# A change to a kernel

A Trainium2 kernel in raw Bass. Each change is traced through the code before it is run; then its result is given, and at the end why.

## The inputs

From the reference program:

~~~python
D_MODEL = 2048
BATCH = 1
SEQ = 256
DEPTH = 4
N_MIXERS = 3
ROPE_THETA = 10000.0
EPS = 1e-6
NEG = -1e30
DA_QK_DIM = 128
DA_V_DIM = 2 * DA_QK_DIM
DA_HEADS = D_MODEL // DA_V_DIM
DA_WIDTH = DA_HEADS * DA_V_DIM
DA_QBLOCK = 128
DA_IN = 2 * DA_HEADS * DA_QK_DIM * 2 + DA_WIDTH + DA_WIDTH
SW_HEAD_DIM = 64
SW_Q_HEADS = D_MODEL // SW_HEAD_DIM
SW_KV_HEADS = SW_Q_HEADS // 8
SW_GROUP = SW_Q_HEADS // SW_KV_HEADS
SW_WIDTH = SW_Q_HEADS * SW_HEAD_DIM
WINDOW = 128
SW_IN = SW_WIDTH + 2 * SW_KV_HEADS * SW_HEAD_DIM + SW_WIDTH
ML_HEADS = 8
ML_V_DIM = D_MODEL // ML_HEADS
ML_QK_DIM = ML_V_DIM // 2
ML_WIDTH = ML_HEADS * ML_V_DIM
ML_CHUNK = 64
ML_IN = 2 * ML_HEADS * ML_QK_DIM + ML_WIDTH + ML_WIDTH + 2 * ML_HEADS + ML_WIDTH
N_A = (DEPTH + 2) // 3
N_B = (DEPTH + 1) // 3
N_C = DEPTH // 3
kernel_name = "hybrid_diffattn_swa_sink_mlstm_gated"
_drawn_inputs = setup_inputs
def setup_inputs(seed: int = 0) -> dict:
    key = jax.random.key(seed)
    ks = jax.random.split(key, 16)
    f32 = jnp.float32
    nrm = lambda k, shape, s: jax.random.normal(k, shape, f32) * s
    x = jax.random.normal(ks[0], (BATCH, SEQ, D_MODEL), f32)
    positions = jnp.broadcast_to(jnp.arange(SEQ, dtype=jnp.int32), (BATCH, SEQ))
    norm_g = 1.0 + nrm(ks[1], (DEPTH, D_MODEL), 0.02)
    final_g = 1.0 + nrm(ks[2], (D_MODEL,), 0.02)
    da_w_in = nrm(ks[3], (N_A, D_MODEL, DA_IN), D_MODEL ** -0.5)
    da_w_out = nrm(ks[4], (N_A, DA_WIDTH, D_MODEL), DA_WIDTH ** -0.5)
    da_lambda = nrm(ks[5], (N_A, 4, DA_QK_DIM), 0.1)
    da_subln_g = 1.0 + nrm(ks[6], (N_A, DA_V_DIM), 0.02)
    sw_w_in = nrm(ks[7], (N_B, D_MODEL, SW_IN), D_MODEL ** -0.5)
    sw_w_out = nrm(ks[8], (N_B, SW_WIDTH, D_MODEL), SW_WIDTH ** -0.5)
    sw_sinks = nrm(ks[9], (N_B, SW_Q_HEADS), 0.5)
    ml_w_in = nrm(ks[10], (N_C, D_MODEL, ML_IN), D_MODEL ** -0.5)
    ib = nrm(ks[11], (N_C, ML_HEADS), 0.1)
    fb = 3.0 + nrm(ks[12], (N_C, ML_HEADS), 0.5)
    ml_b_gates = jnp.concatenate([ib, fb], axis=-1)
    ml_w_out = nrm(ks[13], (N_C, ML_WIDTH, D_MODEL), ML_WIDTH ** -0.5)
    ml_norm_g = 1.0 + nrm(ks[14], (N_C, ML_V_DIM), 0.02)
    return {"x": x, "positions": positions, "norm_g": norm_g, "final_g": final_g,
            "da_w_in": da_w_in, "da_w_out": da_w_out, "da_lambda": da_lambda, "da_subln_g": da_subln_g,
            "sw_w_in": sw_w_in, "sw_w_out": sw_w_out, "sw_sinks": sw_sinks,
            "ml_w_in": ml_w_in, "ml_b_gates": ml_b_gates, "ml_w_out": ml_w_out, "ml_norm_g": ml_norm_g}
def setup_inputs(seed=0):
    import zlib
    import numpy as np
    out = dict(_drawn_inputs(seed))
    spreads = {}
    factors = {'final_g': 2.766, 'da_subln_g': 4.482, 'sw_sinks': 5.723, 'ml_norm_g': 8.0}
    for name, (base, spread) in spreads.items():
        noise = np.random.default_rng([zlib.crc32(name.encode()), seed]).standard_normal(out[name].shape)
        drawn = base * np.exp(spread * noise) if base else spread * noise
        out[name] = __import__('jax').numpy.asarray(drawn.astype(out[name].dtype))
    for name, factor in factors.items():
        out[name] = (out[name] * factor).astype(out[name].dtype)
    return out
~~~

## The kernel

This version passes the check below. Parts that the changes do not touch are left out, as marked.

~~~python
import math
from contextlib import ExitStack
import numpy as np
import concourse.bass as bass
from concourse import mybir
P = 128
F32 = mybir.dt.float32
F32R = mybir.dt.float32r
I32 = mybir.dt.int32
ALU = mybir.AluOpType
ACT = mybir.ActivationFunctionType
AX_X = mybir.AxisListType.X
D = 2048
S = 256
T = S // P
KC = D // P
JW = 512
PAIRS = KC // 2
RING = 8
# ... lines 20 to 25 left out
LAYERS = [("da", 0), ("sw", 0), ("ml", 0), ("da", 1)]
NL = len(LAYERS)
HEAD_JOBS = {"da": 0, "sw": 1, "ml": 0}
ITER_JOBS = {"da": 4, "sw": 2, "ml": 4}
ITER_EMPTIED_BY = {"da": ["act", "act", "dve", "dve"], "sw": ["act", "dve"], "ml": ["act", "dve", "act", "dve"]}
OUT_JOBS = D // JW
# ... lines 32 to 38 stand in the diff
SW = dict(kv_evac=3, sink_set=10, v_stage=14, k_T=5, k_hi=9, k_lo=(10, 13), q_evac=11, q_T=11, q_hi=(15, 16), q_lo=(15, 15, 17, 18),
          score=12, softmax=16, p_T=14, p_copy=18, pv=(17, 19, 21, 23), o_sum=(22, 24, 26, 28),
          sink=(20, 24), den=(22, 25), g_tanh=19, gate=20, g_scale=(23, 26), g_T=(22, 24),
          o_gate=(26, 28), o_hi=(27, 29), o_lo=(29, 30))
ML = dict(qk_evac=11, qk_T=15, qk_copy=19, score=(17, 18), decay=(18, 19), weigh=(21, 22),
# ... lines 44 to 51 stand in the diff
    "x_sq":      ((0, 0, 8), (0, 0, 8), (0, 0, 8), (0, 0, 8)),
    "roped":     ((0, 0, 0), (0, 4, 0), (2, 2, 0), (0, 0, 0)),
    "k_hi":      ((0, 0, 0), (0, 0, 0), (4, 0, 0), (0, 0, 0)),
    "sink_set":  ((0, 0, 0), (0, 0, 0), (0, 1, 0), (0, 0, 0)),
    "v_staged":  ((0, 0, 0), (0, 0, 0), (0, 1, 0), (0, 0, 0)),
    "split_hi":  ((0, 0, 0), (0, 0, 0), (0, 4, 0), (0, 0, 0)),
    "split_lo":  ((0, 0, 0), (0, 0, 0), (0, 2, 0), (0, 0, 0)),
    "neg_max":   ((0, 0, 0), (0, 4, 0), (0, 8, 0), (0, 0, 0)),
    "qk_hi":     ((0, 0, 0), (0, 4, 0), (0, 0, 0), (0, 2, 0)),
    "v_hi":      ((0, 0, 0), (0, 2, 0), (0, 1, 0), (0, 2, 0)),
# ... lines 62 to 67 stand in the diff
    "ot_lo":     ((0, 0, 0), (0, 2, 0), (0, 0, 0), (0, 2, 0)),
    "ot_done":   ((0, 0, 0), (0, 0, 0), (0, 2, 0), (0, 0, 0)),
    "p_whole":   ((0, 0, 0), (0, 0, 0), (0, 0, 0), (0, 2, 0)),
# ... lines 71 to 81 left out
KINDS = ("start", "da", "sw", "ml")
def _bases():
    kinds = ["start"] + [k for k, _ in LAYERS]
    out = {}
    for name, by_kind in COUNTS.items():
        at, n = {}, 0
        for l, kind in enumerate(kinds):
            at[l - 1] = n
            head, per, tail = by_kind[KINDS.index(kind)]
# ... lines 91 to 98 left out
def in_iter(l, name, i, n):
    head, per, _ = _counts(l, name)
    return i * per + (BASE[name][l] + head + n)
def in_out(l, name, n):
    head, per, _ = _counts(l, name)
    return BASE[name][l] + head + per * ITERS + n
def _jobs():
    first, loop, out, by = [], [], [], []
    for kind, _ in LAYERS:
# ... lines 108 to 114 left out
JOB0, LOOP0, OUT0, EMPTIED_BY = _jobs()
# ... lines 116 to 132 left out
        self.at, self.per = self.n, per
# ... lines 134 to 142 left out
class Place:
    def __init__(self, l, phase, i, idx):
        self.l, self.kind, self.phase, self.i, self.idx = l, LAYERS[l][0], phase, i, idx
        self.period = PAIRS * ITER_JOBS[self.kind]
        self.first = isinstance(i, int)
        self.start = l == 0 and phase == "iter" and self.first
    def due(self, when):
        if self.phase == "iter" and when == self.idx:
            return self.i
        if self.phase == "iter" and when == self.idx + self.period and not self.first:
            return self.i - 1
        if self.phase == "out" and when == self.idx + self.period:
            return ITERS - 1
# ... lines 156 to 164 stand in the diff
    for p in range(PAIRS * HEAD_JOBS[kind]):
        pair(Place(l, "head", None, p), JOB0[l], 0, 0, p)
    for j in range(nj):
        for p in range(PAIRS):
            pair(Place(l, "iter", 0, j * PAIRS + p), LOOP0[l] + j, 0, j, p)
    with eng.Fori(1, ITERS) as i:
        if own:
            own.enter(i, OWN_STEPS[who, kind])
        for j in range(nj):
            for p in range(PAIRS):
                pair(Place(l, "iter", i, j * PAIRS + p), LOOP0[l] + j, i, j, p)
# ... lines 176 to 180 left out
def build(nc, x, positions, norm_g, final_g, da_w_in, da_w_out, da_lambda, da_subln_g, sw_w_in, sw_w_out,
          sw_sinks, ml_w_in, ml_b_gates, ml_w_out, ml_norm_g, freqs, out):
    ctx = ExitStack()
    with ctx:
# ... lines 185 to 188 left out
        xres = sb("xres", [P, T, D])
        xt_hi, xt_lo = sb("xt_hi", [P, KC, S], F32R), sb("xt_lo", [P, KC, S], F32R)
# ... lines 191 to 195 left out
        qs, gs = (sb(n, [P, T, JW]) for n in ("qs", "gs"))
# ... lines 197 to 203 left out
        th = sb("th", [P, T, JW])
        scr = sb("scr", [P, 8, BLK])
        scr_flat = scr[:].rearrange("p a b -> p (a b)")
# ... lines 207 to 217 left out
        gcol = sb("gcol", [P, NL * KC + 6])
# ... lines 219 to 265 left out
        th_rows = th[:].rearrange("p t (c n) -> p (t c) n", c=2)
        def q_part(hi, b, a):
            at = 64 * (a if hi else 1 - a)
            return q_split[at:at + 64].rearrange("p (b c a) n -> p b a c n", b=2, a=2)[:, b, a]
# ... lines 270 to 273 left out
        vs_row, gs_row = scr_flat[0:8], gs[0:8].rearrange("p t n -> p (t n)")
        o_blocks = scr_flat[:, 4 * BLK:4 * BLK + T * JW].rearrange("p (t j n) -> p t j n", t=T, j=4)
        o_dram = nc.dram_tensor("o_turning", (P, T * JW), F32, kind="Internal").ap()
# ... lines 277 to 282 stand in the diff
        gate_rows = th[0:32, 0, 0:S]
        def bank(name):
            return ctx.enter_context(nc.psum_tensor(name, [P, 512], F32))
# ... lines 286 to 290 left out
        raw_full = [sem(f"raw_full{s}") for s in range(PAIRS)]
        raw_half = [sem(f"raw_half{s}") for s in range(PAIRS)]
# ... lines 293 to 296 left out
        full = {n: sem(n + "_full") for n in ("tp_0", "tp_1", "sc_0", "sc_1")}
        free = {n: sem(n + "_free") for n in ("tp_0", "tp_1", "sc_0", "sc_1")}
        sig = {n: sem(n) for n in COUNTS if n not in full}
# ... lines 300 to 305 left out
        x_in = [None] + [sem(f"x_in{n}") for n in range(1, OUT_JOBS)]
# ... lines 307 to 311 left out
        def wait_emptied(eng, l, j, i=0):
            who, value = emptied(l, j, i)
            eng.wait_ge(act_emptied if who == "act" else dve_emptied, value)
        def scale_col(l, c2):
# ... lines 316 to 321 stand in the diff
                cols = slice(JW * n, JW * n + JW)
                sp.dma_start(xres[:, :, cols], x[0, :, cols].rearrange("(t p) n -> p t n", p=P)).then_inc(x_in[n], 16)
            def load_first(w):
                for p in range(PAIRS):
# ... lines 326 to 331 left out
                    if p == 0:
                        sp.dma_start(raw[:, 0, :], rows_of[:, 0]).then_inc(first_in, 16)
                        load_x0(1)
                        sp.dma_start(raw[:, 1, :], rows_of[:, 1]).then_inc(raw_full[0], 16)
                        continue
                    sp.dma_start(raw[:, 2 * s:2 * s + 2, :], rows_of).then_inc(raw_full[s], 16)
            def load_x0(c):
                cols = slice(S * c, S * c + S)
                sp.dma_start(xres[:, :, cols], x[0, :, cols].rearrange("(t p) n -> p t n", p=P)).then_inc(x0_in[c], 16)
            load_x0(0)
            def load_small():
                def small(dst, src):
                    sp.dma_start(dst, src).then_inc(small_in, 16)
# ... lines 345 to 351 left out
            def move_o(l, i, idx):
                at = idx + PAIRS * ITER_JOBS[LAYERS[l][0]]
                if LAYERS[l][0] == "sw":
                    return
                if at == DA["o_write"]:
                    sp.wait_ge(sig["o_turned"], in_iter(l, "o_turned", i, 1))
                    for b in range(4):
                        sp.dma_start(o_rows[:, :, :, b, :], o_blocks[32 * b:32 * b + 32]).then_inc(sig["o_written"], 16)
# ... lines 360 to 365 stand in the diff
                    s = q % PAIRS
                    sp.wait_ge(pairs_done, PAIRS * (OUT0[l] - 1) + q + 1)
# ... lines 368 to 373 stand in the diff
            def load(w, col, J, pair_of=0, also=None):
                for p in range(PAIRS):
                    s = p
                    sp.wait_ge(pairs_done, PAIRS * J + p + 1 - PAIRS)
                    rows_of = w[P * 2 * p:P * 2 * p + 2 * P, :].rearrange("(k p) n -> p k n", p=P)
                    if pair_of:
                        half = JW // 2
                        for a, arrived in enumerate((raw_half, raw_full)):
                            sp.dma_start(raw[:, 2 * s:2 * s + 2, half * a:half * a + half],
                                         rows_of[:, :, bass.ds(col + pair_of * a, half)]).then_inc(arrived[s], 16)
                    else:
                        sp.dma_start(raw[:, 2 * s:2 * s + 2, :], rows_of[:, :, bass.ds(col, JW)])\
                          .then_inc(raw_full[s], 16)
                    if also:
                        also(p)
            for l, (kind, n) in enumerate(LAYERS):
                w_in = {"da": da_w_in, "sw": sw_w_in, "ml": ml_w_in}[kind][n]
                w_out = {"da": da_w_out, "sw": sw_w_out, "ml": ml_w_out}[kind][n]
# ... lines 392 to 414 stand in the diff
                load_out(w_out, l)
            for t in range(T):
                rows_t = slice(P * t, P * t + P)
                sp.wait_ge(y_ready, 3 * t + 1)
                sp.dma_start(out[0, rows_t, 0:JW], xres[:, t, 0:JW]).then_inc(stored, 16)
                sp.wait_ge(y_act, 2 * t + 1)
                sp.dma_start(out[0, rows_t, JW:2 * JW], xres[:, t, JW:2 * JW]).then_inc(stored, 16)
                sp.wait_ge(y_ready, 3 * t + 3)
                sp.dma_start(out[0, rows_t, 3 * JW:], qs[:, t, :]).then_inc(stored, 16)
            sp.wait_ge(stored, 16 * 4 * T)
        @block.gpsimd
        def _(pool):
# ... lines 427 to 454 left out
            for l in range(NL):
                pool.wait_ge(x_summed, l + 1)
                inverse_root(rstd[:], x_ms[:], x_sum[:], D).then_inc(rstd_ready, 1)
# ... lines 458 to 477 left out
            for t in range(T):
                pool.wait_ge(x_summed, NL + t + 1)
                pool.tensor_tensor(rstd[:, t:t + 1], x_ms[:, t:t + 1], half_pow[:, 0:1], ALU.pow).then_inc(rstd_ready, 1)
        @block.scalar
        def _(act):
# ... lines 483 to 487 left out
            def start_up(idx):
# ... lines 489 to 502 left out
                if idx == 30:
                    act.wait_ge(wg_in, 16)
                    act.activation(wg_hi, wg_raw[:], ACT.Copy).then_inc(tables, 1)
            def turned_hi(dst, b, name, index, cols):
                act.wait_ge(full[name], index + 1)
                for c2 in range(2):
                    src = tp[b][:, S * c2:S * c2 + S]
                    col = cols[c2]
                    act.activation(dst(2 * b + c2), src, ACT.Copy, scale=1.0 if col is None else col)\
                       .then_inc(sig["t_hi"], 1)
            def x_square(l, n, t):
                if l >= 0 or n or t:
                    act.wait_ge(sig["x_sq"], in_out(l, "x_sq", 2 * n + t))
# ... lines 516 to 518 left out
                act.activation(junk_x[:], xres[:, t, JW * n:JW * n + JW], ACT.Square,
                               accum_out=x_ss[:, t, n:n + 1]).then_inc(sig["x_sq"], 1)
            def x_squares(l, n):
                for t in range(T):
                    x_square(l, n, t)
# ... lines 524 to 535 stand in the diff
            act.wait_ge(free["sc_1"], 1)
            x_half_turned_hi(-1, 0, 0)
            def evac(l, J, i, b, dst, heads=None):
                act.wait_ge(pairs_done, PAIRS * (J + 1))
                act.wait_ge(rstd_ready, 2 * l + 2)
                for t in range(T):
# ... lines 542 to 544 left out
                    act.activation(dst[:, t], src, ACT.Copy, scale=rstd[:, t:t + 1]).then_inc(act_emptied, 1)
            def v_evac(l, J, i, b, dst, heads=None):
                act.wait_ge(pairs_done, PAIRS * (J + 1))
                act.wait_ge(rstd_ready, 2 * l + 2)
                for t in range(T):
# ... lines 550 to 552 left out
                    act.activation(dst[:, t], src, ACT.Copy, scale=rstd[:, t:t + 1]).then_inc(sig["v_hi"], 1)
            def tanh_half(l, J, i, b, dst):
                act.wait_ge(pairs_done, PAIRS * (J + 1))
# ... lines 556 to 560 left out
            def take(dst, name, b_ap, index):
                act.wait_ge(full[name], index + 1)
                act.activation(dst, b_ap, ACT.Copy).then_inc(free[name], 1)
            def exps(l, i, m, slot):
                scale = (128 if LAYERS[l][0] == "da" else 64) ** -0.5
                act.wait_ge(sig["neg_max"], in_iter(l, "neg_max", i, m + 1))
                for t in range(T):
                    cols = slice(0, P) if t == 0 else slice(P, BLK)
                    act.activation(scr[:, slot, cols], scr[:, slot, cols], ACT.Exp, bias=neg_max_t[:, slot, t:t + 1],
                                   scale=scale, accum_out=exp_sum[:, slot, t:t + 1]).then_inc(sig["exp_done"], 1)
            def squares(l, i, h, scale=None):
                ml = LAYERS[l][0] == "ml"
                act.wait_ge(full[f"sc_{h}"], in_iter(l, f"sc_{h}", i, 2 if ml else 3))
                if ml:
                    act.wait_ge(full[f"tp_{h}"], in_iter(l, f"tp_{h}", i, 2))
                for t in range(T):
# ... lines 577 to 579 left out
                    act.activation(junk_o[:], ml_values(h, t)[:, 0:S] if ml else sc[h][:, S * t:S * t + S], ACT.Square,
                                   scale=1.0 if scale is None else scale(h, t),
                                   accum_out=o_ss[:, h, t:t + 1]).then_inc(sig["ssq_done"], 1)
            def o_turned_hi(l, i):
                act.wait_ge(sig["o_moved"], in_iter(l, "o_moved", i, 16))
                for c in range(4):
                    dst = ot_hi[:, bass.ds(4 * i + c, 1), :].rearrange("p a (j n) -> p (a j) n", n=32)
                    act.activation(dst, o_chunk(c), ACT.Copy, scale=scale_col(l, c % 2)).then_inc(sig["t_hi"], 1)
            def side_da(w, l):
# ... lines 589 to 593 left out
                if (i := w.due(DA["q_copy"])) is not None:
                    for b in range(2):
                        act.wait_ge(full[f"tp_{b}"], in_iter(l, f"tp_{b}", i, 1))
                        act.activation(q1_hi[:, 2 * b:2 * b + 2, :], turned(b)[:, :, P:S], ACT.Copy).then_inc(sig["qk_hi"], 1)
                if (i := w.due(DA["k_evac"])) is not None:
                    evac(l, job(i, 1), i, 1 - par, ks)
                if (i := w.due(DA["k_copy"])) is not None:
                    for b in range(2):
                        act.wait_ge(full[f"tp_{b}"], in_iter(l, f"tp_{b}", i, 2))
                        act.activation(kT_hi[:, 2 * b:2 * b + 2, :], turned(b), ACT.Copy).then_inc(sig["qk_hi"], 1)
# ... lines 604 to 608 left out
                for h in range(2):
                    if (i := w.due(DA["p_copy"][h])) is not None:
                        act.wait_ge(full[f"tp_{h}"], in_iter(l, f"tp_{h}", i, 3))
                        act.activation(p_hi[:, h, :], tp[h][:, 0:BLK], ACT.Copy).then_inc(sig["p_hi"], 1)
# ... lines 613 to 619 left out
            def side_sw(w, l):
# ... lines 621 to 639 left out
                for h in range(8):
                    if (i := w.due(SW["softmax"] + h)) is not None:
                        exps(l, i, h, h)
                    if (i := w.due(SW["p_copy"] + h)) is not None:
# ... lines 644 to 647 left out
                        act.activation(sw_p_hi[g % 2][:, b, :], tp[b][:, 0:BLK], ACT.Copy).then_inc(sig["p_hi"], 1)
# ... lines 649 to 657 left out
            def side_sw_first(w, l):
# ... lines 659 to 665 left out
                for b in range(2):
                    if (i := w.due(SW["o_hi"][b])) is not None:
                        act.wait_ge(free[f"tp_{b}"], in_iter(l, f"tp_{b}", i, 6))
                        act.activation(ot_hi[:, bass.ds(4 * i + 2 * b, 2), :], th_rows[:, 2 * b:2 * b + 2, :], ACT.Copy)\
                           .then_inc(sig["t_hi"], 1)
            to_view = scr_flat[:, 4 * BLK:4 * BLK + T * JW].rearrange("p (t n) -> p t n", t=T)
            def side_ml(w, l):
# ... lines 673 to 675 left out
                if w.phase == "iter" and w.first:
# ... lines 677 to 688 left out
                    if w.idx == 17:
                        act.wait_ge(full["tp_1"], in_head(l, "tp_1", 3))
                        act.activation(exp_nm[:], tp[1][:, 0:16].rearrange("p (t h) -> p t h", t=T), ACT.Exp, scale=-1.0)\
                           .then_inc(free["tp_1"], 1)
# ... lines 693 to 698 left out
                if (i := w.due(ML["qk_copy"])) is not None:
                    act.wait_ge(full["tp_0"], in_iter(l, "tp_0", i, 1))
                    act.activation(ml_q_hi[:, 0:2, :], turned(0), ACT.Copy).then_inc(sig["qk_hi"], 1)
                    act.wait_ge(full["tp_1"], in_iter(l, "tp_1", i, 1))
                    act.activation(ml_k0_hi[:, 0:2, :], turned(1)[:, :, 0:P], ACT.Copy).then_inc(sig["qk_hi"], 1)
                for h in range(2):
                    if (i := w.due(ML["decay"][h])) is not None:
                        act.wait_ge(sig["decay_arg"], in_iter(l, "decay_arg", i, h + 1))
                        act.activation(scr[:, h, :], scr[:, h, :], ACT.Exp, scale=-1.0).then_inc(sig["exp_done"], 1)
                for h in range(2):
                    if (i := w.due(ML["weigh"][h])) is not None:
                        act.wait_ge(sig["p_whole"], in_iter(l, "p_whole", i, h + 1))
                        act.activation(p_hi[:, h, :], scr[:, 2 + h, :], ACT.Copy).then_inc(sig["p_hi"], 1)
# ... lines 712 to 717 left out
                if (i := w.due(ML["o_tanh"])) is not None:
                    act.wait_ge(pairs_done, PAIRS * (job(i, 2) + 1))
                    for t in range(T):
                        act.activation(to_view[:, t, :], acc[par][t][:], ACT.Tanh, scale=rstd_half[:, t:t + 1])\
                           .then_inc(act_emptied, 1)
                if (i := w.due(ML["g_tanh"])) is not None:
                    tanh_half(l, job(i, 3), i, 1 - par, th)
                if (i := w.due(ML["o_split"])) is not None:
                    o_turned_hi(l, i)
            sides = {"da": side_da, "sw": side_sw, "ml": side_ml}
            def pair(w, j0, i, j, p):
                J = j0 + ITER_JOBS[w.kind] * i
# ... lines 730 to 736 stand in the diff
                else:
                    sides[w.kind](w, w.l)
                if w.start and w.idx == 0:
                    act.wait_ge(first_in, 16)
                    act.activation(w_hi[:, 0, :], raw[:, 0, :], ACT.Copy).then_inc(first_hi, 1)
                act.wait_ge(raw_full[p], 16 * J + 16)
                if w.kind == "ml" and w.phase == "iter" and j == 0:
                    act.wait_ge(raw_half[p], i * 16 + 16)
                if not (j0 == 0 and w.first and p < LAG):
                    act.wait_ge(pairs_done, PAIRS * J + p + 1 - LAG)
                q = 2 * (p % LAG)
                if w.start and w.idx == 0:
                    act.activation(w_hi[:, 1, :], raw[:, 1, :], ACT.Copy).then_inc(hi_ready, 1)
                else:
                    act.activation(w_hi[:, q:q + 2, :], raw[:, 2 * p:2 * p + 2, :], ACT.Copy).then_inc(hi_ready, 1)
# ... lines 752 to 757 left out
            act.wait_ge(y_gained, T * (OUT_JOBS - 1))
            for t in range(T):
                act.wait_ge(rstd_ready, 2 * NL + t + 1)
                for n in (1, 2):
                    part = xres[:, t, JW * n:JW * n + JW]
                    act.activation(part, part, ACT.Copy, scale=rstd[:, t:t + 1]).then_inc(y_act, 1)
                act.wait_ge(y_act, 2 * t + 2)
                act.dma_start(out[0, P * t:P * t + P, 2 * JW:3 * JW], xres[:, t, 2 * JW:3 * JW]).then_inc(stored, 16)
        @block.tensor
        def _(pe):
            def fill_wait(name, index):
                if not isinstance(index, int) or index > 0:
                    pe.wait_ge(free[name], index)
            def turn(dst, src, last=None):
                n = src.shape[0]
                m = pe.transpose(dst, src, ident[0:n, 0:n])
                if last is not None:
                    m.then_inc(full[last], 1)
            def turn_four(src, index, b):
                fill_wait(f"tp_{b}", index)
# ... lines 778 to 780 left out
                             src(t)[:, P * (2 * b + c):P * (2 * b + c) + P],
                             f"tp_{b}" if c + t == 2 else None)
            def turn_eight(src, index):
# ... lines 784 to 791 stand in the diff
            pe.wait_ge(gains_in, 16)
            turn(sc[1][:, 0:64], rows[0:64, :], "sc_1")
            for b in range(2):
                pe.wait_ge(x0_in[b], 16)
                turn_four(lambda t: xres[:, t, 0:JW], 0, b)
# ... lines 797 to 802 left out
            def weighted(out0, out1, h, va, vb):
                p = [(p_hi[:, h, P * c:P * c + P], p_lo[:, h, P * c:P * c + P]) for c in range(3)]
                first = three(out0, *p[0], *va, True, True)
                three(out1, *p[1], *va, True, False)
                return first, three(out1, *p[2], *vb, False, True)
            def mixed(h, index):
                name = f"sc_{h}"
                fill_wait(name, index)
# ... lines 811 to 839 left out
            def side_sw(w, l):
# ... lines 841 to 850 left out
                for g in range(4):
                    if (i := w.due(SW["pv"][g])) is not None:
# ... lines 853 to 857 left out
                        hi, lo = sw_p_hi[g % 2], sw_p_lo[g % 2]
# ... lines 859 to 893 left out
            def gates(w, l):
                if w.idx == 2:
# ... lines 896 to 900 left out
                    m.then_inc(full["tp_0"], 1)
                if w.idx == 4:
                    pe.wait_ge(free["tp_0"], in_head(l, "tp_0", 1))
                    for t in range(T):
                        m = pe.matmul(tp[1][:, 16 * t:16 * t + 16], gate_rows[:, P * t:P * t + P], fold[:], start=True, stop=True)
                    m.then_inc(full["tp_1"], 1)
                if w.idx == 7:
# ... lines 908 to 910 left out
                    pe.matmul(tp[1][:, 16:24], ones[:], lf[:, 0, :], start=True, stop=True).then_inc(full["tp_1"], 1)
# ... lines 912 to 929 left out
            def side_ml(w, l):
# ... lines 931 to 935 left out
                for h in range(2):
# ... lines 937 to 943 left out
                    if (i := w.due(ML["pv"][h])) is not None:
# ... lines 945 to 951 left out
                        first, last = weighted(ml_values(h, 0), ml_values(h, 1), h, va, vb)
                        first.then_inc(full[f"sc_{h}"], 1)
                        last.then_inc(full[f"tp_{h}"], 1)
            sides = {"da": side_da, "sw": side_sw, "ml": side_ml}
            def inputs_ready(w, j, p):
                if w.start and j == 0:
                    pe.wait_ge(free[f"tp_{p % 2}"], in_out(-1, f"tp_{p % 2}", p // 2 + 1))
                    return
                for b in {0: (0, 1), 6: (0,), 7: (1,)}.get(p, ()):
                    name = f"tp_{b}"
                    if w.phase == "out" and j == 0 and w.kind == "sw":
                        pe.wait_ge(sig["ot_done"], in_iter(w.l, "ot_done", ITERS - 2 if p == 0 else ITERS - 1,
                                                           2 if p == 0 else b + 1))
# ... lines 965 to 972 stand in the diff
                if w.start and w.idx == 0:
                    pe.wait_ge(first_lo, 1)
                else:
                    pe.wait_ge(lo_ready, PAIRS * J + p + 1)
                slot, whole = 2 * (p % LAG), 2 * p
                if w.phase == "out":
                    j, p = OUT_ORDER[w.idx]
                    j0 = OUT0[w.l] + j
                b = j0 % 2
                if p == 0:
                    if w.phase == "iter" and not w.first and j < 2:
# ... lines 984 to 991 left out
                hi, lo = (ot_hi, ot_lo) if w.phase == "out" else (xt_hi, xt_lo)
                def chunk(k, t):
                    c = slice(P * t, P * t + P)
                    at, at_lo = (slot + k - 2 * p) % RING, whole + k - 2 * p
                    stop = k == KC - 1 or (j0 == J0_LAST and t == 1 and k == KC - RING - 1)
                    return three(acc[b][t][:], hi[:, k, c], lo[:, k, c], w_hi[:, at, :], w_lo[:, at_lo, :], k == 0, stop)
                if J0_LAST == j0 and p >= PAIRS - LAG:
                    for k in (2 * p, 2 * p + 1):
                        m = chunk(k, 0)
                    if p == PAIRS - 1:
                        m.then_inc(tiles_done, 1)
                        wait_emptied(pe, NL - 1, J0_LAST - 1)
                        for n in range(2):
                            cols = slice(S * n, S * n + S)
                            for k in range(KC - RING, KC):
                                at, at_lo = (slot + k - 2 * p) % RING, whole + k - 2 * p
# ... lines 1008 to 1017 left out
                if w.start and w.idx in (0, 1, 3):
                    n = {0: 1, 1: 2, 3: 3}[w.idx]
                    pe.wait_ge(x_in[n], 16)
                    x_turn(-1, n)
                if w.start and w.idx == 5:
                    pe.wait_ge(gains_in, 48)
                    fill_wait("sc_1", 1)
# ... lines 1025 to 1033 stand in the diff
        @block.vector
        def _(dve):
            own = Own(dve, dve_own)
            def chain(instruction):
                own.step(instruction)
                own.wait()
            TWO_PI = 2 * math.pi
            c1 = float(np.float32(6.28125))
            c2 = math.floor((TWO_PI - c1) * 2 ** 20) / 2 ** 20
            c3 = float(np.float32(TWO_PI - c1 - c2))
# ... lines 1044 to 1066 left out
            dve.tensor_copy(gcol[:, 0:64], sc[1][:, 0:64]).then_inc(free["sc_1"], 1)
            dve.wait_ge(free["sc_1"], 1)
            def start_up(idx):
# ... lines 1070 to 1092 left out
                if idx == 15:
                    dve.wait_ge(full["sc_1"], 2)
                    dve.tensor_copy(gcol[:, 64:70], sc[1][:, 0:6]).then_inc(free["sc_1"], 1)
                    dve.wait_ge(free["sc_1"], 2)
                    for j, init in enumerate(inits):
                        cols = gcol[:, NL * KC + 2 * j:NL * KC + 2 * j + 2]
# ... lines 1099 to 1108 left out
            def turned_lo(dst_lo, dst_hi, b, name, index, cols, hi_at):
                dve.wait_ge(full[name], index + 1)
                dve.wait_ge(sig["t_hi"], hi_at + 2)
                for c2 in range(2):
                    src = tp[b][:, S * c2:S * c2 + S]
                    col = cols[c2]
                    op = dve.scalar_tensor_tensor(dst_lo(2 * b + c2), src, 1.0 if col is None else col,
                                                  dst_hi(2 * b + c2), ALU.mult, ALU.subtract)
                    if c2 == 1:
                        op.then_inc(free[name], 1)
# ... lines 1119 to 1130 stand in the diff
                    dve.wait_ge(free[f"sc_{h}"], in_iter(l, f"sc_{h}", i, uses))
                    if LAYERS[l][0] == "ml":
                        dve.wait_ge(free[f"tp_{h}"], in_iter(l, f"tp_{h}", i, 2))
                if not (isinstance(i, int) and i == 0):
                    dve.wait_ge(sig["o_moved"], in_iter(l, "o_moved", i, 0))
                op = dve.transpose(o_blocks.rearrange("p t j (k n) -> p t k j n", n=32),
                                   gs[:].rearrange("p t (k j n) -> p t k j n", k=4, j=4))
                op.then_inc(sig["o_turned"], 1)
            def o_turned_lo(l, i):
                dve.wait_ge(sig["o_moved"], in_iter(l, "o_moved", i, 16))
                for c in range(4):
                    lo, hi = (buf[:, bass.ds(4 * i + c, 1), :].rearrange("p a (j n) -> p (a j) n", n=32)
                              for buf in (ot_lo, ot_hi[:].bitcast(F32)))
                    if c % 2 == 0:
                        dve.wait_ge(sig["t_hi"], in_iter(l, "t_hi", i, c + 2))
# ... lines 1146 to 1148 left out
            def sum_squares(l):
                dve.wait_ge(sig["x_sq"], in_out(l, "x_sq", 8))
                dve.tensor_reduce(x_sum[:], x_ss[:], AX_X, ALU.add).then_inc(x_summed, 1)
            x_half_turned_lo(-1, 0, 0)
            def take(dst, name, b_ap, index):
                dve.wait_ge(full[name], index + 1)
                dve.tensor_copy(dst, b_ap).then_inc(free[name], 1)
# ... lines 1156 to 1169 left out
            def row_maxima(l, i, m, slot, bank, index, mask):
                kind = LAYERS[l][0]
                name = f"sc_{bank}"
                dve.wait_ge(full[name], index + 1)
# ... lines 1174 to 1189 left out
                dve.wait_ge(free[name], index + 1)
# ... lines 1191 to 1196 left out
            def gate(l, J, i, b, base_ap=None):
                dve.wait_ge(pairs_done, PAIRS * (J + 1))
# ... lines 1199 to 1390 left out
            def gates(w, l):
# ... lines 1392 to 1397 left out
                    dve.tensor_copy(gate_rows, tp[0][0:32, 0:S]).then_inc(free["tp_0"], 1)
# ... lines 1399 to 1420 left out
                    dve.tensor_copy(F_t[:].rearrange("p a b -> p (a b)"), tp[1][:, 0:24]).then_inc(free["tp_1"], 1)
# ... lines 1422 to 1429 left out
                    dve.tensor_copy(F_r[:], r[:, 1]).then_inc(free["tp_0"], 1)
                    dve.wait_ge(free["tp_0"], in_head(l, "tp_0", 2))
                    own.wait()
                for n in range(7):
                    if w.idx == 14 + n // 4:
                        step = 2 ** n
                        src, dst = (run_a, run_b) if n % 2 == 0 else (run_b, run_a)
# ... lines 1437 to 1442 left out
                if w.idx == 15:
                    src, dst = run_b, run_a
# ... lines 1445 to 1448 left out
                    hi, lo = (m_split[at:at + 8].rearrange("p (t n) -> p t n", t=T) for at in (0, 32))
                    dve.tensor_tensor(m_r[:], top, F_r[:], ALU.add).then_inc(gate_dve, 1)
                    chain(dve.tensor_copy(hi, top))
                    dve.tensor_tensor(lo, top, hi.bitcast(F32), ALU.subtract).then_inc(gate_dve, 1)
            to_view = scr_flat[:, 4 * BLK:4 * BLK + T * JW].rearrange("p (t n) -> p t n", t=T)
            def side_ml(w, l):
# ... lines 1455 to 1465 left out
                for h in range(2):
                    if (i := w.due(ML["decay"][h])) is not None:
# ... lines 1468 to 1473 left out
                        head = 2 * i + h
# ... lines 1475 to 1521 left out
            sides = {"da": side_da, "sw": side_sw, "ml": side_ml}
            def final_gain(n):
                dve.wait_ge(final_in, 16)
                dve.wait_ge(sig["x_sq"], in_out(NL - 1, "x_sq", 2 * n + 2))
                for t in range(T):
                    part = xres[:, t, JW * n:JW * n + JW]
                    dve.tensor_tensor(part, part, shared[:, JW * n:JW * n + JW], ALU.mult).then_inc(y_gained, 1)
            def add_residual(l, n):
                b = (OUT0[l] + n) % 2
                dve.wait_ge(pairs_done, PAIRS * OUT0[l] + X_END[n])
# ... lines 1532 to 1545 stand in the diff
                if w.start and w.idx == 0:
                    dve.wait_ge(first_hi, 1)
                    dve.tensor_tensor(w_lo[:, 0, :], raw[:, 0, :], w_hi[:, 0, :].bitcast(F32), ALU.subtract)\
                       .then_inc(first_lo, 1)
                dve.wait_ge(hi_ready, PAIRS * J + p + 1)
                q = 2 * (p % LAG)
                if w.start and w.idx == 0:
                    dve.tensor_tensor(w_lo[:, 1, :], raw[:, 1, :], w_hi[:, 1, :].bitcast(F32), ALU.subtract)\
                       .then_inc(lo_ready, 1)
                else:
                    two = slice(2 * p, 2 * p + 2)
                    dve.tensor_tensor(w_lo[:, two, :], raw[:, two, :], w_hi[:, q:q + 2, :].bitcast(F32),
                                      ALU.subtract).then_inc(lo_ready, 1)
# ... lines 1559 to 1564 left out
            dve.wait_ge(sig["x_sq"], in_out(NL - 1, "x_sq", 2 * last))
            dve.wait_ge(pairs_done, PAIRS * J0_LAST + PAIRS - LAG)
            part = xres[:, 1, JW * last:]
            chain(dve.tensor_tensor(part, part, acc[J0_LAST % 2][1][:], ALU.add))
            def add_and_square(t, n):
                cols = slice(JW * last + S * n, JW * last + S * n + S)
# ... lines 1571 to 1583 left out
            for t in range(T):
# ... lines 1585 to 1587 left out
                dve.wait_ge(rstd_ready, 2 * NL + t + 1)
                scale = rstd[:, t:t + 1]
                part = xres[:, t, 0:JW]
                dve.tensor_scalar(part, part, scale, None, ALU.mult).then_inc(y_ready, 1)
# ... lines 1592 to 1594 left out
                dve.tensor_scalar(qs[:, t, 0:S], qs[:, t, 0:S], scale, None, ALU.mult).then_inc(y_ready, 1)
# ... lines 1596 to 1614 left out
~~~

## The check

Each version is built for the chip and then run in the instruction-level simulator with its race detector on. The run must end, and the outputs must be finite and agree with the reference within bounds. A version can fail by a data race, a semaphore race, a deadlock, NaN or inf, wrong values, a read of memory that it has not written, or a refusal by the build. The simulator fills memory that was never written with NaN and refuses most reads of bytes that still belong to an earlier tile. The race detector takes semaphore waits and drains, with what follows from them, as order. Queue order serves between TensorE's matmuls and transposes, except in the row-tile case below; on another engine it does not order a compute instruction's write after an earlier compute instruction's read, whatever the distance. It also counts as data races, when nothing orders them, two engines on one PSUM bank and 32-partition quadrant, reads included; two matmuls from different row tiles of one tiling mode into one bank and quadrant; and two Pool instructions in which different Q7 cores both read or both write the same 16 partitions, the cores being counted from each operand's start partition. A wait on an engine's compute instruction covers its earlier compute instructions. Most reads of SBUF or PSUM bytes last written under another tensor's name are refused, padding included.

## Change 1, to the kernel above

~~~diff
--- before.py
+++ after.py
@@ -32,7 +32,10 @@
 BLK = 3 * P
 OUT_ORDER = ([(0, p) for p in range(6)] + [(1, p) for p in range(6)] + [(0, 6), (0, 7), (1, 6), (1, 7)]
              + [(n, p) for n in (2, 3) for p in range(PAIRS)])
-X_SUM, X_TURN, X_SPLIT, X_END = (18, 20, 27, 3), (16, 18, 25, 1), (20, 22, 29, 5), (14, 16, 24, 32)
+X_SUM, X_TURN, X_TOTAL, X_END = (18, 20, 27, 35), 33, 37, (14, 16, 24, 32)
+X_WRITE, X_READ = (22, 24, 31, 39), (24, 26, 33, 41)
+X_SPLIT, X_SPLIT_PE = (24, 26, 33, 40), 37
+MOVED = {"da": 4, "sw": 3, "ml": 4}
 DA = dict(q_evac=11, q_T=10, q_copy=14, k_evac=19, k_T=18, k_copy=22, v_evac=27,
           score=20, softmax=24, diff=(26, 28), p_T=(24, 26), p_copy=(28, 30), pv=(27, 29), ssq=(31, 33),
           g_tanh=35, gate=36, mix=37, o_write=42, o_read=44, o_split=43)
@@ -44,8 +47,8 @@
           v_evac=19, pv=(20, 21), den=25, ssq=26, comb=29, o_tanh=27,
           g_tanh=35, gate=36, mix=37, o_write=42, o_read=44, o_split=43)
 COUNTS = {
-    "tp_0":      ((0, 0, 4), (0, 3, 4), (0, 6, 4), (2, 2, 4)),
-    "tp_1":      ((0, 0, 4), (0, 3, 4), (0, 6, 4), (3, 2, 4)),
+    "tp_0":      ((0, 0, 4), (0, 3, 0), (0, 6, 1), (2, 2, 0)),
+    "tp_1":      ((0, 0, 4), (0, 3, 0), (0, 6, 1), (3, 2, 0)),
     "sc_0":      ((0, 0, 0), (0, 3, 0), (0, 8, 0), (2, 2, 0)),
     "sc_1":      ((2, 0, 0), (0, 3, 0), (1, 4, 0), (2, 2, 0)),
     "t_hi":      ((0, 0, 16), (0, 4, 16), (0, 2, 16), (0, 4, 16)),
@@ -62,6 +65,12 @@
     "p_hi":      ((0, 0, 0), (0, 2, 0), (0, 8, 0), (0, 2, 0)),
     "o_rest":    ((0, 0, 0), (0, 0, 0), (0, 4, 0), (0, 0, 0)),
     "g_scaled":  ((0, 0, 0), (0, 0, 0), (0, 2, 0), (0, 0, 0)),
+    "x_turned":  ((0, 0, 0), (0, 0, 4), (0, 0, 3), (0, 0, 4)),
+    "x_written_0": ((0, 0, 0), (0, 0, 128), (0, 0, 128), (0, 0, 128)),
+    "x_written_1": ((0, 0, 0), (0, 0, 128), (0, 0, 64), (0, 0, 128)),
+    "x_moved_0": ((0, 0, 0), (0, 0, 32), (0, 0, 32), (0, 0, 32)),
+    "x_moved_1": ((0, 0, 0), (0, 0, 32), (0, 0, 16), (0, 0, 32)),
+    "x_lo":      ((0, 0, 0), (0, 0, 4), (0, 0, 3), (0, 0, 4)),
     "o_turned":  ((0, 0, 0), (0, 1, 0), (0, 0, 0), (0, 1, 0)),
     "o_written": ((0, 0, 0), (0, 64, 0), (0, 0, 0), (0, 64, 0)),
     "o_moved":   ((0, 0, 0), (0, 16, 0), (0, 0, 0), (0, 16, 0)),
@@ -156,9 +165,13 @@
         return None
     def x_due(self, places):
         if self.phase == "out":
-            return (self.l, places.index(self.idx)) if self.idx in places[:-1] else None
-        opening = self.phase == "head" or (self.phase == "iter" and self.first and not HEAD_JOBS[self.kind])
-        return (self.l - 1, OUT_JOBS - 1) if opening and self.idx == places[-1] and self.l > 0 else None
+            return (self.l, places.index(self.idx)) if self.idx in places else None
+        if self.phase == "iter" and not self.first or self.l == 0:
+            return None
+        at = PAIRS * OUT_JOBS + self.idx + (PAIRS * HEAD_JOBS[self.kind] if self.phase == "iter" else 0)
+        return (self.l - 1, places.index(at)) if at in places else None
+def x_split_at(l):
+    return X_SPLIT if MOVED[LAYERS[l][0]] == OUT_JOBS else X_SPLIT[:3] + (X_SPLIT_PE,)
 def walk(eng, l, pair, own=None, who=None):
     kind = LAYERS[l][0]
     nj = ITER_JOBS[kind]
@@ -277,6 +290,18 @@
         o_rows = o_dram.rearrange("(j n) (t i r) -> n t j i r", j=4, t=T, i=4)
         def o_chunk(c):
             return th[:].rearrange("p t (j k n) -> p (t j) k n", j=4, k=4)[:, :, c, :]
+        x_dram = [nc.dram_tensor(f"x_turning{b}", (P, T * JW), F32, kind="Internal").ap() for b in range(2)]
+        x_rows = [d.rearrange("(j n) (t i r) -> n t j i r", j=4, t=T, i=4) for d in x_dram]
+        x_blocks = [scr_flat[:, 4 * BLK:4 * BLK + T * JW].rearrange("p (t j n) -> p t j n", t=T, j=4),
+                    gs[:].rearrange("p t (j n) -> p t j n", j=4)]
+        x_landed = [th, qs]
+        def x_chunk(n, c):
+            return x_landed[n % 2][:].rearrange("p t (j k n) -> p (t j) k n", j=4, k=4)[:, :, c, :]
+        def x_on_pe(l, n):
+            return l < 0 or l < NL - 1 and n >= MOVED[LAYERS[l][0]]
+        def x_tp(l, n):
+            use = n if l < 0 else n - MOVED[LAYERS[l][0]]
+            return [in_out(l, f"tp_{b}", use) for b in range(2)]
         RUN = T * (PAD + P)
         run_a, run_b = (vs_row[:, RUN * n:RUN * n + RUN].rearrange("p (t n) -> p t n", t=T) for n in range(2))
         F_r, m_r = (gs_row[:, S * n:S * n + S].rearrange("p (t n) -> p t n", t=T) for n in range(2))
@@ -316,6 +341,9 @@
             kind, j = LAYERS[l]
             at = NL * KC + {"da": 2 * j, "ml": 4}.get(kind, 0) + c2
             return None if kind == "sw" else gcol[:, at:at + 1]
+        def x_split_due(w):
+            l = w.l if w.phase == "out" else w.l - 1
+            return w.x_due(x_split_at(l)) if l >= 0 else None
         @block.sync
         def _(sp):
             def load_x(n):
@@ -360,6 +388,20 @@
                 if at == DA["o_read"]:
                     sp.wait_ge(sig["o_written"], in_iter(l, "o_written", i, 64))
                     sp.dma_start(th[:].rearrange("p t n -> p (t n)"), o_dram).then_inc(sig["o_moved"], 16)
+            def move_x(l, at):
+                for n in range(MOVED[LAYERS[l][0]] if 0 <= l < NL - 1 else 0):
+                    b, use = n % 2, n // 2
+                    if at == X_WRITE[n]:
+                        sp.wait_ge(sig["x_turned"], in_out(l, "x_turned", n + 1))
+                        for i in range(4):
+                            sp.dma_start(x_rows[b][:, :, :, i, :], x_blocks[b][32 * i:32 * i + 32])\
+                              .then_inc(sig[f"x_written_{b}"], 16)
+                    if at == X_READ[n]:
+                        sp.wait_ge(sig[f"x_written_{b}"], in_out(l, f"x_written_{b}", 64 * (use + 1)))
+                        if use:
+                            sp.wait_ge(sig["x_lo"], in_out(l, "x_lo", n - 1))
+                        sp.dma_start(x_landed[b][:].rearrange("p t n -> p (t n)"), x_dram[b])\
+                          .then_inc(sig[f"x_moved_{b}"], 16)
             def load_out(w, l):
                 for q in range(len(OUT_ORDER)):
                     n, p = OUT_ORDER[q]
@@ -368,6 +410,7 @@
                     rows_of = w[P * 2 * p:P * 2 * p + 2 * P, :].rearrange("(k p) n -> p k n", p=P)
                     sp.dma_start(raw[:, 2 * s:2 * s + 2, :], rows_of[:, :, JW * n:JW * n + JW]).then_inc(raw_full[s], 16)
                     move_o(l, ITERS - 1, q)
+                    move_x(l, q)
                     if l == NL - 1 and q == 2 * PAIRS:
                         sp.dma_start(shared[:],
                                      final_g.rearrange("(a n) -> a n", a=1).to_broadcast([P, D])).then_inc(final_in, 16)
@@ -392,23 +435,29 @@
                 def iteration(i):
                     J = LOOP0[l] + ITER_JOBS[kind] * i
                     opening = l == 0 and isinstance(i, int)
-                    moves = None if isinstance(i, int) else lambda p: move_o(l, i - 1, PAIRS + p)
+                    ahead = PAIRS * (OUT_JOBS + HEAD_JOBS[kind])
+                    def moves(p):
+                        if isinstance(i, int):
+                            move_x(l - 1, ahead + PAIRS + p)
+                        else:
+                            move_o(l, i - 1, PAIRS + p)
+                    moves_0 = (lambda p: move_x(l - 1, ahead + p)) if isinstance(i, int) else None
                     if kind == "da":
                         for j in range(4):
                             if opening and j == 0:
                                 load_first(w_in)
                             else:
-                                load(w_in, D * j + JW * i, J + j, also=moves if j == 1 else None)
+                                load(w_in, D * j + JW * i, J + j, also={0: moves_0, 1: moves}.get(j))
                     elif kind == "sw":
-                        load(w_in, JW * i, J)
+                        load(w_in, JW * i, J, also=moves_0)
                         load(w_in, D + JW + JW * i, J + 1)
                     else:
-                        load(w_in, JW // 2 * i, J, pair_of=D // 2)
+                        load(w_in, JW // 2 * i, J, pair_of=D // 2, also=moves_0)
                         load(w_in, D + JW * i, J + 1, also=moves)
                         load(w_in, 2 * D + JW * i, J + 2)
                         load(w_in, 3 * D + 16 + JW * i, J + 3)
                 if kind == "sw":
-                    load(w_in, D, JOB0[l])
+                    load(w_in, D, JOB0[l], also=lambda p: move_x(l - 1, PAIRS * OUT_JOBS + p))
                 iteration(0)
                 with sp.Fori(1, ITERS) as i:
                     iteration(i)
@@ -524,12 +573,19 @@
             def x_turned_hi(l, n):
                 if l == NL - 1:
                     return
+                if not x_on_pe(l, n):
+                    act.wait_ge(sig[f"x_moved_{n % 2}"], in_out(l, f"x_moved_{n % 2}", 16 * (n // 2 + 1)))
+                    for c in range(4):
+                        at = KC * (l + 1) + 4 * n + c
+                        dst = xt_hi[:, 4 * n + c, :].rearrange("p (j n) -> p j n", n=32)
+                        act.activation(dst, x_chunk(n, c), ACT.Copy, scale=gcol[:, at:at + 1]).then_inc(sig["t_hi"], 1)
+                    return
                 for b in range(2):
                     x_half_turned_hi(l, n, b)
             def x_half_turned_hi(l, n, b):
                 at = KC * (l + 1) + 4 * n + 2 * b
                 cols = [gcol[:, at + c2:at + c2 + 1] for c2 in range(2)]
-                turned_hi(lambda c: xt_hi[:, 4 * n + c, :], b, f"tp_{b}", in_out(l, f"tp_{b}", n), cols)
+                turned_hi(lambda c: xt_hi[:, 4 * n + c, :], b, f"tp_{b}", x_tp(l, n)[b], cols)
             act.dma_start(rows[0:64, :], norm_g.rearrange("l (c p) -> (l c) p", p=P)).then_inc(gains_in, 16)
             act.wait_ge(consts, 1)
             act.activation(junk_x[:, 0:1], ident[:, 0:1], ACT.Copy).then_inc(act_started, 1)
@@ -730,7 +786,7 @@
                 if (ln := w.x_due(X_SUM)) is not None:
                     wait_emptied(act, ln[0], OUT0[ln[0]] + ln[1])
                     x_squares(*ln)
-                if (ln := w.x_due(X_SPLIT)) is not None:
+                if (ln := x_split_due(w)) is not None:
                     x_turned_hi(*ln)
                 if w.kind == "sw":
                     side_sw_first(w, w.l)
@@ -784,8 +840,7 @@
                 for b in range(2):
                     turn_four(src, index[b], b)
             def x_turn(l, n):
-                if l < NL - 1:
-                    turn_eight(lambda t: xres[:, t, JW * n:JW * n + JW], [in_out(l, f"tp_{b}", n) for b in range(2)])
+                turn_eight(lambda t: xres[:, t, JW * n:JW * n + JW], x_tp(l, n))
             pe.wait_ge(consts, 1)
             for _ in range(5):
                 pe.matmul(sc[0][:, 0:P], ident[:], ident[:], start=True, stop=True)
@@ -965,8 +1020,11 @@
                     elif w.phase == "out" and j == 0:
                         pe.wait_ge(sig["ot_lo"], in_iter(w.l, "ot_lo", ITERS - 2 if p == 0 else ITERS - 1,
                                                          2 if p == 0 else b + 1))
-                    if w.first_job_of_layer:
-                        pe.wait_ge(free[name], in_out(w.l - 1, name, 3 if p == 0 else 4))
+                if w.first_job_of_layer:
+                    for b in {6: (0,), 7: (1,)}.get(p, ()) if x_on_pe(w.l - 1, OUT_JOBS - 1) else ():
+                        pe.wait_ge(free[f"tp_{b}"], x_tp(w.l - 1, OUT_JOBS - 1)[b] + 1)
+                    if p % 2 == 0 and not x_on_pe(w.l - 1, p // 2):
+                        pe.wait_ge(sig["x_lo"], in_out(w.l - 1, "x_lo", p // 2 + 1))
             def pair(w, j0, i, j, p):
                 J = j0 + ITER_JOBS[w.kind] * i
                 w.first_job_of_layer = j0 == JOB0[w.l] and (w.phase == "head" or w.first)
@@ -1025,9 +1083,9 @@
                     pe.transpose(sc[1][:, 0:6], rows[64:70, :], ident[64:70, 64:70]).then_inc(full["sc_1"], 1)
                 if w.start and w.idx == 28:
                     pe.wait_ge(consts, 6)
-                if (ln := w.x_due(X_TURN)) is not None:
-                    wait_emptied(pe, ln[0], OUT0[ln[0]] + ln[1])
-                    x_turn(*ln)
+                if (ln := w.x_due((X_TURN,))) is not None and x_on_pe(ln[0], OUT_JOBS - 1):
+                    wait_emptied(pe, ln[0], OUT0[ln[0]] + OUT_JOBS - 1)
+                    x_turn(ln[0], OUT_JOBS - 1)
                 sides[w.kind](w, w.l)
             for l in range(NL):
                 walk(pe, l, pair)
@@ -1119,12 +1177,23 @@
             def x_turned_lo(l, n):
                 if l == NL - 1:
                     return
+                if not x_on_pe(l, n):
+                    dve.wait_ge(sig[f"x_moved_{n % 2}"], in_out(l, f"x_moved_{n % 2}", 16 * (n // 2 + 1)))
+                    for c in range(4):
+                        at = KC * (l + 1) + 4 * n + c
+                        lo, hi = (buf[:, 4 * n + c, :].rearrange("p (j n) -> p j n", n=32)
+                                  for buf in (xt_lo, xt_hi[:].bitcast(F32)))
+                        if c % 2 == 0:
+                            dve.wait_ge(sig["t_hi"], in_out(l, "t_hi", 4 * n + c + 2))
+                        op = dve.scalar_tensor_tensor(lo, x_chunk(n, c), gcol[:, at:at + 1], hi, ALU.mult, ALU.subtract)
+                    op.then_inc(sig["x_lo"], 1)
+                    return
                 for b in range(2):
                     x_half_turned_lo(l, n, b)
             def x_half_turned_lo(l, n, b):
                 at = KC * (l + 1) + 4 * n + 2 * b
                 turned_lo(lambda c: xt_lo[:, 4 * n + c, :], lambda c: xt_hi[:, 4 * n + c, :].bitcast(F32), b, f"tp_{b}",
-                          in_out(l, f"tp_{b}", n), [gcol[:, at + c2:at + c2 + 1] for c2 in range(2)],
+                          x_tp(l, n)[b], [gcol[:, at + c2:at + c2 + 1] for c2 in range(2)],
                           in_out(l, "t_hi", 4 * n + 2 * b))
             def o_turn(l, i, uses):
                 for h in range(2):
@@ -1532,14 +1601,19 @@
                 for t in range(T):
                     part = xres[:, t, JW * n:JW * n + JW]
                     dve.tensor_tensor(part, part, acc[b][t][:], ALU.add).then_inc(dve_emptied, 1)
+                if l < NL - 1 and not x_on_pe(l, n):
+                    wait_emptied(dve, l, OUT0[l] + n)
+                    dve.transpose(x_blocks[n % 2].rearrange("p t j (k n) -> p t k j n", n=32),
+                                  xres[:, :, JW * n:JW * n + JW].rearrange("p t (k j n) -> p t k j n", k=4, j=4))\
+                       .then_inc(sig["x_turned"], 1)
             def pair(w, j0, i, j, p):
                 J = j0 + ITER_JOBS[w.kind] * i
                 if (ln := w.x_due(X_SUM)) is not None:
                     add_residual(*ln)
-                if (ln := w.x_due(X_SPLIT)) is not None:
+                if (ln := w.x_due((X_TOTAL,))) is not None:
+                    sum_squares(ln[0])
+                if (ln := x_split_due(w)) is not None:
                     x_turned_lo(*ln)
-                    if ln[1] == OUT_JOBS - 1:
-                        sum_squares(ln[0])
                     if ln[0] == NL - 1:
                         final_gain(ln[1])
                 sides[w.kind](w, w.l)
~~~

### Trace

1. Hunks in order.
- Constants: `X_SUM` last place is now 35 (same point as the old 3, counted from the layer's out phase). `X_TURN` is 33 alone, `X_TOTAL` 37, `X_SPLIT` (24, 26, 33, 40), with `X_SPLIT_PE`, `X_WRITE`, `X_READ` and `MOVED` new.
- `COUNTS`: the tp_0 and tp_1 tails shrink to 0 (da, ml) and 1 (sw); x_turned, x_written_*, x_moved_* and x_lo are added.
- `x_due`: places now count past 32 into the next layer.
- New DRAM tensors `x_turning0/1`; views over scr (from 4*BLK), gs, th and qs.
- `x_split_due` is added. SP gains `move_x`, called from `load_out` and from the first jobs of the next layer.
- ACT and DVE split from th or qs for moved blocks.
- PE turns only n = 3 of sw, plus start-up, and waits on x_lo.
- DVE `add_residual` adds a block transpose; `sum_squares` moves to place 37; `final_gain` stays under the split test.

2. Spaces and operands. scr holds 8*384 = 3072 columns, and the x block takes 1536 to 2559, which is inside. The other views alias existing tensors of 1024 columns, and DRAM is used by DMA only. The DVE transpose is 32x32, SBUF to SBUF, fp32, in the same form as `o_turn`. The four DMAs per block give 64 on x_written_b, and the tails of 128 (64 for the single odd block of sw) agree with that.

3. Block n=0 of layer 0 (da). DVE idx 18 adds, `wait_emptied(dve, l, OUT0[l] + n)` covers the add, and the transpose increments x_turned to 1. SP q=22 waits for x_turned 1, having already loaded pair 22, so DVE pair 18 is not starved. SP q=24 waits x_written_0 64 and loads th. ACT and DVE at idx 24 wait x_moved_0 16. Old readers of th are the o split at idx 11 on ACT and DVE. DVE waited on t_hi there up to c+2 = 4, and x_turned comes later on DVE, so the read into th is ordered.

4. Are the shared buffers reused safely? n=2 writes x_blocks[0] at DVE idx 27, after DVE waited x_moved_0 at idx 24, which follows x_written_0 64. The DRAM write of n=2 follows x_turned 3, itself after that same wait, so it follows the DRAM read of n=0. The second read into th waits for x_lo 1, and DVE raises x_lo after t_hi 4n+4, so ACT's reads are included. n=3 repeats this with x_moved_1 and x_lo 2. These orders hold.

5. Could PE starve in the next layer? PE p=0, 2, 4, 6 wait for x_lo 1, 2, 3, 4. n=2 is split at place 33. SP there needs only pairs of the out phase done, and x_turned 3 comes at DVE idx 27. n=3 is split at place 40. SP place 41 needs pairs 0 and 1 of the new layer, whose only x_lo wait on PE is for x_lo 1. ACT and DVE reach place 40 after preparing pairs 0 to 7, which `LAG` bounds by earlier PE pairs (its value is not printed; PE runs up to p=5 without x_lo 4). For sw, `ahead` is 40 in the first iteration and the head covers 32 to 39, so 41 is reached at p=1. No cycle appears between those engines.

6. Does q_evac at 11 overwrite qs while n=3 is being read? `evac` waits `PAIRS * (J + 1)`, and PE waited for x_lo 4 at p=6 of the layer's first job. Ordered.

7. sw to ml. n=3 goes by PE at place 33 and is split at 37, with one tail use of each tp bank: `x_tp` gives use 3-3 = 0. PE p=6 and p=7 wait for that use plus 1. n=2 lies in th, which ML's `gate_rows` overwrites. DVE makes that copy after PE's gate product in tp_0; the waits before that product are in left-out lines. The next printed use of the bank sits behind the single sw tail use in count, whose free comes from DVE at place 37, after its th reads. Nothing printed contradicts that order.

8. Now the last layer, l = 3, kind da. No x is turned: `x_on_pe` is False, `move_x` has range 0, `add_residual` skips the transpose under `l < NL - 1`, and the turned functions return. What about `final_gain`? It hangs on `if (ln := x_split_due(w)) is not None:`. For w.l = 3 in the out phase this is `w.x_due(x_split_at(3))`. MOVED["da"] is 4 = OUT_JOBS, so the places are (24, 26, 33, 40).

9. The out phase has len(OUT_ORDER) = 6+6+4+16 = 32 pairs, idx 0 to 31. `self.idx in places` hits at 24 (n=0) and 26 (n=1). 33 and 40 lie in a following layer, through `return (self.l - 1, places.index(at))`, and no layer follows 3. Before the change the third place was 29, inside the phase, so final_gain(2) ran there. Now final_gain(2) runs nowhere in the printed code.

10. The count: each `final_gain` gives T = 2 increments of y_gained, so 4 in all against 6 before. ACT's tail has `act.wait_ge(y_gained, T * (OUT_JOBS - 1))`, that is 2*3 = 6. Could the left-out DVE lines after the walk make up the two? They are untouched by the diff, and in the passing version 0, 1 and 2 already gave exactly 6, the number that wait asks for. A further printed increment of y_gained does not exist. If an unseen one did fill the count, columns 1024 to 1535 would still go out without final_g, whose factor is 2.766, and be wrong.

11. What follows: ACT stays at y_gained >= 6, never raises y_act, and SP stops at `sp.wait_ge(y_act, 2 * t + 1)` for t=0. The stored count is never reached. DVE and Pool can finish, but the kernel cannot.

12. Weighing. The transfers through DRAM, the aliases and the x_lo waits close as far as printed. The one certain fault is the place 33 that the last layer never visits, which drops final_gain(2) and leaves y_gained at 4 of 6 on every schedule. The forecast is a hang at the end of the run, with wrong values the lesser alternative if an unseen increment exists.

Verdict before the run: it deadlocks (chance of passing: 4 in 100).

### Result

The version deadlocked.

~~~text
DeadlockException: Deadlock detected!
simulate(): machine quiescent with 7 timeline(s) still parked — deadlock:
  The program has branches, so an instruction said to be still to come may never run.
  Core 0: DVE is stuck at I-13583 (EventSemaphore, just before kernel.py:1642): y_gained (Sem190) is 4 and must be >= 6. Everything found on this core that adds to it has run; DVE I-13565 (TensorTensor, kernel.py:1597) is the last in program order.
  Core 0: ACT is stuck at I-4308 (EventSemaphore, just before kernel.py:819): y_gained (Sem190) is 4 and must be >= 6. Everything found on this core that adds to it has run; DVE I-13565 (TensorTensor, kernel.py:1597) is the last in program order.
  Core 0: SP is stuck at I-1710 (DMACopy, kernel.py:468): y_ready (Sem191) is 0 and must be >= 1. DVE I-13600 (TensorScalarPtr, kernel.py:1665) would add 1, but comes 12 instructions after I-13583, where DVE is stuck; 5 more instructions would add to it.
  Core 0: PL is stuck at I-1875 (TensorTensor, kernel.py:529): x_summed (Sem169) is 4 and must be >= 5. DVE I-14009 (ISA, kernel.py:1649) would add 1, but comes 11 instructions after I-13583, where DVE is stuck; 1 more instruction would add to it.
  Core 0: PE is stuck at I-13624 (EventSemaphore, just after kernel.py:857): barrier_Pool_Activation_PE_DVE_SP_release (Sem97) is 0 and must be >= 1. PL I-13631 (EventSemaphore) would add 4, but comes 5 instructions after I-1875, where PL is stuck.
~~~

## Trying a fix

Steps 9 and 10 found it: place 33 never comes for layer 3, so `final_gain(2)` is dropped. Hence `y_gained` is 4 and must be >= 6, on ACT and also on DVE, whose halt leaves `y_ready` at 0 and `x_summed` at 4. The last layer needs a third place inside its phase.

~~~diff
--- before.py
+++ after.py
@@ -172,4 +172,6 @@
         return (self.l - 1, places.index(at)) if at in places else None
 def x_split_at(l):
+    if l == NL - 1:
+        return X_SPLIT[:2] + (29,)
     return X_SPLIT if MOVED[LAYERS[l][0]] == OUT_JOBS else X_SPLIT[:3] + (X_SPLIT_PE,)
 def walk(eng, l, pair, own=None, who=None):
~~~

Layer 3 now has places 24, 26 and 29, so `final_gain(2)` runs where it did before the change, after the ACT squares of place 27 for which it waits, and `y_gained` reaches 6. No count changes, and the other layers keep their places. The turned functions still return for layer 3. The remaining risk is a second fault in the new traffic over `scr`, `gs`, `th` and `qs` that the deadlock kept from being reported. Chance of passing: 86 in 100.

The patched version passed the check.

The run confirms the cause: with 29 as layer 3's third place, the wait for 6 is met, and no second fault shows in the simulator; the patched version was not run on a chip. The patch cures the fault, because columns 1024 to 1535 get `final_g` again. It gives up nothing of the change: layers 0 to 2 keep their split places and the route through DRAM. The printed code shows no other place to mend.

## Why change 1 failed

The rule that decides is the code's own arithmetic: an out phase has 32 pairs, and a later place is reached only through a following layer, which layer 3 does not have. Before the change the third place, 29, lay inside the phase, so three calls of T = 2 met the tail's count. A chip would hang too (not run): the Trainium skill's page on debugging hangs lists unsatisfiable semaphore waits as a usual cause.

The trace in hindsight. The forecast of a deadlock was right, and steps 8 to 10 decided it.

Step 11 is false twice. "DVE and Pool can finish": DVE is stuck at I-13583 on `y_gained`, and Pool on `x_summed`, 4 of 5. "SP stops at `sp.wait_ge(y_act, 2 * t + 1)`": SP is stuck earlier, on `y_ready`, the `3 * t + 1` wait at t=0.

Steps 5 and 7 rested partly on left-out lines (the value of `LAG`, the waits before the gate product). The message confirms that no further increment of `y_gained` was found. The patched version keeps the DRAM route, so its orders pass in the simulator; that settles nothing about the chip.

To carry over. When a table of schedule places is moved past the end of a phase into the next layer, check every action that shares its test in the last layer, which has no successor, and recount the semaphore that the tail waits on.
